# Stick-breaking attention values: transposed weights and value tiles split into float32r high and low halves, with a three-product matmul

A Trainium2 kernel in Tile, reviewed for correctness before it was run.

## The reference

~~~python
import jax, jax.numpy as jnp
from jax import lax
import numpy as np
D_MODEL = 1024
BATCH = 1
SEQ = 512
DEPTH = 2
RET_HEADS = 4
RET_DK = 128
RET_DV = 256
RET_QK = RET_HEADS * RET_DK
RET_V = RET_HEADS * RET_DV
RET_CHUNK = 128
ROPE_BASE = 10000.0
SB_HEADS = 8
SB_DH = 64
SB_W = SB_HEADS * SB_DH
SB_BLOCK = 128
FF = ((8 * D_MODEL + 3 * 256 - 1) // (3 * 256)) * 256
NORM_EPS = 1e-6
IN_SPLITS = (RET_QK, RET_QK, RET_V, RET_V, SB_W, SB_W, SB_W, D_MODEL, D_MODEL)
IN_COLS = sum(IN_SPLITS)
kernel_name = "hybrid_retention_stickbreaking_gated"
def _rmsnorm(x, g):
    x32 = x.astype(jnp.float32)
    y = x32 * lax.rsqrt(jnp.mean(x32 * x32, axis=-1, keepdims=True) + NORM_EPS)
    return (y * g.astype(jnp.float32)).astype(x.dtype)
def _split_cols(p):
    offs = np.cumsum(IN_SPLITS)[:-1].tolist()
    return jnp.split(p, offs, axis=-1)
def _rope(x):
    S, d = x.shape[1], x.shape[-1]
    half = d // 2
    pos = jnp.arange(S, dtype=jnp.float32)
    inv = 1.0 / (ROPE_BASE ** (jnp.arange(half, dtype=jnp.float32) / half))
    ang = pos[:, None] * inv[None, :]
    cos = jnp.cos(ang)[None, :, None, :]
    sin = jnp.sin(ang)[None, :, None, :]
    x32 = x.astype(jnp.float32)
    x1, x2 = x32[..., :half], x32[..., half:]
    return jnp.concatenate([x1 * cos - x2 * sin, x1 * sin + x2 * cos], axis=-1)
def _retention_chunkwise(q, k, v):
    B, S, H, DK = q.shape
    DV = v.shape[-1]
    C = RET_CHUNK
    N = S // C
    log_g = jnp.log1p(-jnp.exp2(-5.0 - jnp.arange(H, dtype=jnp.float32)))
    q = q.reshape(B, N, C, H, DK)
    k = k.reshape(B, N, C, H, DK)
    v = v.reshape(B, N, C, H, DV)
    i = jnp.arange(C, dtype=jnp.float32)
    diff = i[:, None] - i[None, :]
    dec = jnp.where(diff[None] >= 0,
                    jnp.exp(log_g[:, None, None] * jnp.maximum(diff, 0.0)[None]), 0.0)
    scores = jnp.einsum('bnihd,bnjhd->bnhij', q, k) * dec[None, None]
    o_intra = jnp.einsum('bnhij,bnjhe->bnihe', scores, v)
    k_dec = jnp.exp(log_g[:, None] * (C - 1.0 - i)[None, :])
    kv = jnp.einsum('bnjhd,hj,bnjhe->nbhde', k, k_dec, v)
    chunk_dec = jnp.exp(log_g * C)[None, :, None, None]
    def step(R, kv_n):
        return chunk_dec * R + kv_n, R
    _, R_prev = lax.scan(step, jnp.zeros((B, H, DK, DV), jnp.float32), kv)
    q_dec = jnp.exp(log_g[:, None] * (i + 1.0)[None, :])
    o_cross = jnp.einsum('bnihd,nbhde,hi->bnihe', q, R_prev, q_dec)
    return (o_intra + o_cross).reshape(B, S, H, DV)
def _head_norm(y):
    mu = jnp.mean(y, axis=-1, keepdims=True)
    var = jnp.mean(jnp.square(y - mu), axis=-1, keepdims=True)
    return (y - mu) * lax.rsqrt(var + NORM_EPS)
def _stick_breaking(q, k, v):
    B, S, H, d = q.shape
    scale = d ** -0.5
    outs = []
    for blk in range(S // SB_BLOCK):
        start, end = blk * SB_BLOCK, (blk + 1) * SB_BLOCK
        qb = q[:, start:end]
        kk = k[:, :end]
        vv = v[:, :end]
        z = jnp.einsum('bqhd,bkhd->bhqk', qb, kk).astype(jnp.float32) * scale
        q_pos = start + jnp.arange(SB_BLOCK)
        k_pos = jnp.arange(end)
        mask = (k_pos[None, :] < q_pos[:, None])[None, None]
        log_beta = jax.nn.log_sigmoid(z)
        log_one_minus = jnp.where(mask, jax.nn.log_sigmoid(-z), 0.0)
        suffix = lax.cumsum(log_one_minus, axis=3, reverse=True) - log_one_minus
        A = jnp.where(mask, jnp.exp(log_beta + suffix), 0.0)
        outs.append(jnp.einsum('bhqk,bkhd->bqhd', A.astype(v.dtype), vv))
    return jnp.concatenate(outs, axis=1)
def _mixer(h, w_in, w_ret_o, w_sb_o, w_out):
    B, S, _ = h.shape
    proj = jnp.einsum('bsd,df->bsf', h, w_in)
    rq, rk, rv, rg, sq, sk, sv, gr, gs = _split_cols(proj)
    rq = _rope(rq.reshape(B, S, RET_HEADS, RET_DK))
    rk = _rope(rk.reshape(B, S, RET_HEADS, RET_DK)) * (RET_DK ** -0.5)
    rv = rv.reshape(B, S, RET_HEADS, RET_DV).astype(jnp.float32)
    ret = _head_norm(_retention_chunkwise(rq, rk, rv)).reshape(B, S, RET_V).astype(h.dtype)
    ret = ret * jax.nn.silu(rg)
    ret = jnp.einsum('bsv,vd->bsd', ret, w_ret_o)
    sb = _stick_breaking(sq.reshape(B, S, SB_HEADS, SB_DH),
                         sk.reshape(B, S, SB_HEADS, SB_DH),
                         sv.reshape(B, S, SB_HEADS, SB_DH)).reshape(B, S, SB_W)
    sb = jnp.einsum('bsv,vd->bsd', sb, w_sb_o)
    merged = jax.nn.sigmoid(gr) * ret + jax.nn.sigmoid(gs) * sb
    return jnp.einsum('bsd,de->bse', merged, w_out)
def _swiglu(h, w_gate_up, w_down):
    gu = jnp.einsum('bsd,df->bsf', h, w_gate_up)
    g, u = gu[..., :FF], gu[..., FF:]
    return jnp.einsum('bsf,fd->bsd', jax.nn.silu(g) * u, w_down)
def setup_inputs(seed: int = 0) -> dict:
    key = jax.random.key(seed)
    ks = jax.random.split(key, 10)
    f32 = jnp.float32
    def w(k, shape, fan_in):
        return jax.random.normal(k, shape, f32) * (fan_in ** -0.5)
    return {
        "x": jax.random.normal(ks[0], (BATCH, SEQ, D_MODEL), f32),
        "norm_mix": 1.0 + 0.02 * jax.random.normal(ks[1], (DEPTH, D_MODEL), f32),
        "w_in": w(ks[2], (DEPTH, D_MODEL, IN_COLS), D_MODEL),
        "w_ret_o": w(ks[3], (DEPTH, RET_V, D_MODEL), RET_V),
        "w_sb_o": w(ks[4], (DEPTH, SB_W, D_MODEL), SB_W),
        "w_out": w(ks[5], (DEPTH, D_MODEL, D_MODEL), D_MODEL),
        "norm_ffn": 1.0 + 0.02 * jax.random.normal(ks[6], (DEPTH, D_MODEL), f32),
        "w_gate_up": w(ks[7], (DEPTH, D_MODEL, 2 * FF), D_MODEL),
        "w_down": w(ks[8], (DEPTH, FF, D_MODEL), FF),
        "norm_final": 1.0 + 0.02 * jax.random.normal(ks[9], (D_MODEL,), f32),
    }
def reference(x, norm_mix, w_in, w_ret_o, w_sb_o, w_out, norm_ffn, w_gate_up, w_down, norm_final):
    h = x
    for layer in range(DEPTH):
        hn = _rmsnorm(h, norm_mix[layer])
        h = h + _mixer(hn, w_in[layer], w_ret_o[layer], w_sb_o[layer], w_out[layer])
        hn = _rmsnorm(h, norm_ffn[layer])
        h = h + _swiglu(hn, w_gate_up[layer], w_down[layer])
    return _rmsnorm(h, norm_final)
_drawn_inputs = setup_inputs
def setup_inputs(seed=0):
    import zlib
    import numpy as np
    out = dict(_drawn_inputs(seed))
    spreads = {}
    factors = {'norm_ffn': 2.759, 'norm_final': 2.853}
    for name, (base, spread) in spreads.items():
        noise = np.random.default_rng([zlib.crc32(name.encode()), seed]).standard_normal(out[name].shape)
        drawn = base * np.exp(spread * noise) if base else spread * noise
        out[name] = __import__('jax').numpy.asarray(drawn.astype(out[name].dtype))
    for name, factor in factors.items():
        out[name] = (out[name] * factor).astype(out[name].dtype)
    return out
~~~

## The kernel before

This version passed the check below.

~~~python
from contextlib import ExitStack
import numpy as np
import concourse.bass as bass
import concourse.tile as tile
from concourse import mybir
from concourse._compat import with_exitstack
F32 = mybir.dt.float32
F32R = mybir.dt.float32r
I32 = mybir.dt.int32
BF16 = mybir.dt.bfloat16
AF = mybir.ActivationFunctionType
ALU = mybir.AluOpType
P = 128
D = 1024
T = 512
L = 2
KC = D // P
NT = T // P
RH, DK, DV = 4, 128, 256
SH, SD = 8, 64
FF = 2816
NF = FF // P
EPS = 1e-6
NEG = -1e30
ORDER = "S0 A0 B0 C0 S1 T0 A1 V0+B1 C1 S2 T1 A2 V1+B2 C2 S3 T2 A3 V2+B3 C3 -0 T3 V3"
DOWN = [(0, 8), (8, 15), (15, 22)]
class Trunk:
    def __init__(self, ctx, tc):
        self.tc, self.nc = tc, tc.nc
        pool = lambda name, bufs, **k: ctx.enter_context(tc.tile_pool(name=name, bufs=bufs, **k))
        self.const = pool("const", 1)
        self.xgp = pool("xgp", 1)
        self.wp = pool("wp", 3)
        self.low = pool("low", 17)
        self.rawp = pool("rawp", 3)
        self.res = pool("res", 1)
        self.sm = pool("sm", 2)
        self.slots = pool("slots", 37)
        self.psg = pool("psg", 4, space=bass.MemoryType.PSUM)
        self.psa = pool("psa", 4, space=bass.MemoryType.PSUM)
    def unit(self, src, n=1024):
        nc = self.nc
        raw = self.rawp.tile([P, 1024], F32, name="raw", tag="raw")
        with self.tc.issue_after(self.last_load):
            nc.sync.dma_start(out=raw[:, :n], in_=src)
        hi = self.wp.tile([P, 1024], F32R, name="whi", tag="whi")
        nc.scalar.activation(hi[:, :n], raw[:, :n], AF.Copy)
        lo = self.wp.tile([P, 1024], F32R, name="wlo", tag="wlo")
        nc.vector.tensor_tensor(out=lo[:, :n], in0=raw[:, :n], in1=hi[:, :n], op=ALU.subtract)
        return hi, lo
    def slot(self, name, dt=F32, low=False):
        return (self.low if low else self.slots).tile([P, T], dt, name=name, tag="low" if low else "slot")
    def bank(self):
        return self.psg.tile([P, T], F32, name="g", tag="g")
    def abank(self):
        return self.psa.tile([P, T], F32, name="a", tag="a")
    def mm3(self, out, ah, al, bh, bl, start, stop):
        mm = self.nc.tensor.matmul
        mm(out, lhsT=ah, rhs=bh, start=start, stop=False)
        mm(out, lhsT=ah, rhs=bl, start=False, stop=False)
        mm(out, lhsT=al, rhs=bh, start=False, stop=stop)
    def feature_tile(self, src, xs, ps=None, first=True, last=True, off=0):
        n = len(xs)
        hi, lo = self.unit(src, n * P) if not isinstance(src, tuple) else src
        if ps is None:
            ps = self.bank()
        for c, (xh, xl) in enumerate(xs):
            s = slice(off + c * P, off + (c + 1) * P)
            self.mm3(ps, hi[:, s], lo[:, s], xh, xl, first and c == 0, last and c == n - 1)
        return ps
    def token_tiles(self, srcs, xs, beside):
        ps = [self.bank() for _ in range(NT)]
        for u, src in enumerate(srcs):
            hi, lo = self.unit(src)
            for t in range(NT):
                for c in range(2):
                    xh, xl = xs[2 * u + c]
                    ts, s = slice(t * P, (t + 1) * P), slice(c * T, (c + 1) * T)
                    first, last = u == 0 and c == 0, u == KC // 2 - 1 and c == 1
                    self.mm3_swapped(ps[t], xh[:, ts], xl[:, ts], hi[:, s], lo[:, s], first, last)
            if u < len(srcs) - 1:
                beside()
        return ps
    def mm3_swapped(self, out, ah, al, bh, bl, start, stop):
        mm = self.nc.tensor.matmul
        mm(out, lhsT=ah, rhs=bh, start=start, stop=False)
        mm(out, lhsT=al, rhs=bh, start=False, stop=False)
        mm(out, lhsT=ah, rhs=bl, start=False, stop=stop)
    def rsqrt(self, v, new, on_act=False):
        nc = self.nc
        a, y = new("rs_a"), new("rs_y")
        yi = y.bitcast(I32)
        nc.vector.tensor_single_scalar(out=yi, in_=v.bitcast(I32), scalar=1, op=ALU.logical_shift_right)
        nc.vector.tensor_scalar(out=yi, in0=yi, scalar1=-1, scalar2=0x5F3759DF, op0=ALU.mult, op1=ALU.add)
        for _ in range(3):
            if on_act:
                nc.scalar.activation(a, y, AF.Square)
            else:
                nc.vector.tensor_tensor(out=a, in0=y, in1=y, op=ALU.mult)
            nc.vector.scalar_tensor_tensor(out=a, in0=a, scalar=-0.5, in1=v, op0=ALU.mult, op1=ALU.mult)
            nc.vector.scalar_tensor_tensor(out=y, in0=a, scalar=1.5, in1=y, op0=ALU.add, op1=ALU.mult)
        return y
    def rms_rows(self, acc, width, on_act=True):
        ps = self.abank()
        for i, part in enumerate(self.split(acc, "acc")):
            self.nc.tensor.matmul(ps, lhsT=self.onesr, rhs=part, start=i == 0, stop=i == 1)
        v = self.slot("rs_v")
        self.nc.vector.tensor_scalar(out=v, in0=ps, scalar1=1.0 / width, scalar2=EPS, op0=ALU.mult, op1=ALU.add)
        return self.rsqrt(v, self.slot, on_act)
    def rms_tokens(self, accs, width, ts=range(NT)):
        n = len(ts)
        ps = self.bank()
        for j, t in enumerate(ts):
            for i, acc in enumerate(accs):
                self.nc.tensor.matmul(ps[:, j : j + 1], lhsT=acc[:, t * P : (t + 1) * P], rhs=self.ones[:, 0:1], start=i == 0, stop=i == len(accs) - 1)
        v = self.sm.tile([P, NT], F32, name="rs_v", tag="rs_v")[:, :n]
        self.nc.vector.tensor_scalar(out=v, in0=ps[:, :n], scalar1=1.0 / width, scalar2=EPS, op0=ALU.mult, op1=ALU.add)
        return self.rsqrt(v, lambda name: self.sm.tile([P, NT], F32, name=name, tag=name)[:, :n])
    def start_norm(self, which):
        self.norm_col = which
        self.acc = None
        self.xs = []
    def feed(self, c, square=True):
        nc, x, g = self.nc, self.x[c], self.norms[:, self.norm_col * KC + c : self.norm_col * KC + c + 1]
        xh = self.xgp.tile([P, T], F32R, name=f"xh{c}", tag=f"xh{c}")
        nc.scalar.activation(xh, x, AF.Copy, scale=g)
        xl = self.xgp.tile([P, T], F32R, name=f"xl{c}", tag=f"xl{c}")
        nc.vector.scalar_tensor_tensor(out=xl, in0=x, scalar=g, in1=xh, op0=ALU.mult, op1=ALU.subtract)
        self.xs.append((xh, xl))
        if square:
            self.square(c)
    def load_start(self, xT, norms, wf):
        nc = self.nc
        self.first = {}
        self.tc.keep_in_program_order(nc.scalar.preload_act_table_set("natural_log_exp_and_others"))
        def load(t, src):
            self.last_load = self.tc.keep_in_program_order(nc.sync.dma_start(out=t, in_=src)).ins
        def half(i, k):
            raw, hi, lo = self.slot("raw"), self.slot("whi", F32R), self.slot("wlo", F32R)
            load(raw, wf[8 + i][:, k * T : (k + 1) * T])
            nc.scalar.activation(hi, raw, AF.Copy)
            nc.vector.tensor_tensor(out=lo, in0=raw, in1=hi, op=ALU.subtract)
            self.first[i, k] = hi, lo
        self.start_norm(0)
        nc.scalar.dma_start(out=self.norms, in_=norms)
        for c in range(KC):
            load(self.x[c], xT[c * P : (c + 1) * P, :])
            self.feed(c, square=False)
            if c % 4 == 0:
                half(0, c // 4)
                half(1, c // 4)
            elif c % 4 == 1:
                half(2, c // 4)
                half(3, c // 4)
        for c in range(KC):
            self.square(c)
    def first_tiles(self):
        ps = [self.bank() for _ in range(4)]
        for c, (xh, xl) in enumerate(self.xs):
            for i in range(4):
                hi, lo = self.first[i, c // 4]
                s = slice(c % 4 * P, (c % 4 + 1) * P)
                self.mm3(ps[i], hi[:, s], lo[:, s], xh, xl, c == 0, c == KC - 1)
            if c == 4:
                rb = self.rms_rows(self.acc, D, on_act=False)
        return ps, rb
    def square(self, c):
        nc, x = self.nc, self.x[c]
        if self.acc is None:
            self.acc = self.sm.tile([P, T], F32, name="acc", tag="acc", bufs=1)
            nc.scalar.activation(self.acc, x, AF.Square)
        else:
            sq = self.sm.tile([P, T], F32, name="sq", tag="sq", bufs=2)
            nc.scalar.activation(sq, x, AF.Square)
            nc.gpsimd.tensor_tensor(out=self.acc, in0=self.acc, in1=sq, op=ALU.add)
    def split(self, src, name, low=False):
        nc = self.nc
        h, l = self.slot(name + "_h", F32R, low), self.slot(name + "_l", F32R, low)
        nc.scalar.activation(h, src, AF.Copy)
        nc.vector.tensor_tensor(out=l, in0=src, in1=h, op=ALU.subtract)
        return h, l
    def mixer(self, wf, wt, wsb, wro, wout, tabs, dec):
        nc, xs, slot = self.nc, self.xs, self.slot
        if self.first:
            first, rb = self.first_tiles()
        else:
            first = [self.feature_tile(wf[8], xs)]
            rb = self.rms_rows(self.acc, D)
        def scaled(u, name):
            ps = self.feature_tile(wf[u], xs)
            t = slot(name)
            nc.vector.tensor_tensor(out=t, in0=ps, in1=rb, op=ALU.mult)
            return t
        s_q, s_k = [], []
        for i in range(4):
            ps = first[i] if i < len(first) else self.feature_tile(wf[8 + i], xs)
            t = slot("sq")
            if self.first:
                nc.scalar.activation(t, ps, AF.Copy)
                ps = t
            nc.vector.scalar_tensor_tensor(out=t, in0=ps, scalar=SD**-0.5, in1=rb, op0=ALU.mult, op1=ALU.mult)
            s_q.append(t)
        self.first = None
        for i in range(4):
            s_k.append(scaled(12 + i, "sk"))
        s_v = []
        cosr, sinr = slot("cosr"), slot("sinr")
        for i, t in enumerate((cosr, sinr)):
            nc.scalar.dma_start(out=t, in_=tabs[i])
            nc.vector.tensor_tensor(out=t, in0=t, in1=rb, op=ALU.mult)
        qk = {}
        def rope(which, pr):
            u = which * 4 + pr * 2
            a = self.feature_tile(wf[u], xs)
            beside()
            b = self.feature_tile(wf[u + 1], xs)
            t = [slot("rt") for _ in range(4)]
            for ti, (s, tab) in zip(t, ((a, cosr), (b, sinr), (a, sinr), (b, cosr))):
                nc.vector.tensor_tensor(out=ti, in0=s, in1=tab, op=ALU.mult)
            for j in range(2):
                dst, s = slot("qk"), slice(64 * j, 64 * j + 64)
                nc.vector.tensor_tensor(out=dst[0:64, :], in0=t[0][s, :], in1=t[1][s, :], op=ALU.subtract)
                nc.vector.tensor_tensor(out=dst[64:128, :], in0=t[2][s, :], in1=t[3][s, :], op=ALU.add)
                qk[which, 2 * pr + j] = dst
            beside()
        vc = {}
        def values(half):
            ps = self.token_tiles([wt[half * 4 + i] for i in range(4)], xs, beside)
            for t in range(NT):
                v, (h, l) = slot("v"), (slot("vc_h", F32R, True), slot("vc_l", F32R, True))
                vc[t, half] = h, l
                for j in range(2):
                    c = slice(j * DV, (j + 1) * DV)
                    s = self.sm.tile([P, 1], F32, name="vs", tag="vs")
                    nc.scalar.activation(v[:, c], ps[t][:, c], AF.Copy, scale=ytok[:, t : t + 1], accum_out=s)
                    m = self.sm.tile([P, 1], F32, name="vm", tag="vm")
                    nc.vector.tensor_single_scalar(out=m, in_=s, scalar=-1.0 / DV, op=ALU.mult)
                    nc.scalar.activation(h[:, c], v[:, c], AF.Identity, bias=m)
                    nc.vector.scalar_tensor_tensor(out=l[:, c], in0=v[:, c], scalar=m, in1=h[:, c], op0=ALU.add, op1=ALU.subtract)
        sbx = []
        if self.norm_col:
            self.tc.keep_in_program_order(nc.scalar.preload_act_table_set("natural_log_exp_and_others"))
        ops = {}
        def stacked(pr):
            q, k = s_q[pr], s_k[pr]
            ops[pr] = []
            for j in range(2):
                m, o = slice(64 * j, 64 * j + 64), slice(64 - 64 * j, 128 - 64 * j)
                qq, kk, kl = slot("qq", F32R), slot("kk", F32R), slot("kl", F32R)
                nc.scalar.activation(kk[m, :], k[m, :], AF.Copy)
                nc.scalar.activation(qq[m, :], q[m, :], AF.Copy)
                nc.vector.tensor_tensor(out=qq[o, :], in0=q[m, :], in1=qq[m, :], op=ALU.subtract)
                nc.scalar.activation(kk[o, :], k[m, :], AF.Copy)
                for r in (m, o):
                    nc.vector.tensor_tensor(out=kl[r, :], in0=k[m, :], in1=kk[m, :], op=ALU.subtract)
                ops[pr].append((qq, kk, kl))
        at, cx = {}, {}
        def stick_weights(pr, kind):
            for j in range(2):
                parts = {"A": [(3, 0)], "B": [(2, 0)], "C": [(1, 0), (0, 256)]}[kind]
                n = T if kind == "A" else T - P
                zb = self.abank()
                z = zb[:, :n]
                qq, kk, kl = ops[pr][j]
                for i, o in parts:
                    w, qs = (i + 1) * P, slice(i * P, (i + 1) * P)
                    u = max(w, 2 * P)
                    nc.tensor.matmul(zb[:, o : o + u], lhsT=qq[:, qs], rhs=kk[:, :u], start=True, stop=False, skip_group_check=True)
                    nc.tensor.matmul(zb[:, o : o + u], lhsT=qq[:, qs], rhs=kl[:, :u], start=False, stop=False, skip_group_check=True)
                    nc.tensor.matmul(z[:, o + w - P : o + w], lhsT=self.identb, rhs=self.maskb, start=False, stop=True, skip_group_check=True)
                    cx[pr, j, i] = (kind, j, o)
                w, s = slot("w")[:, :n], slot("z")[:, :n]
                nc.scalar.activation(w, z, AF.Abs)
                nc.scalar.activation(w, w, AF.Exp, scale=-1.0)
                nc.scalar.activation(w, w, AF.Ln, bias=1.0)
                nc.vector.scalar_tensor_tensor(out=w, in0=z, scalar=0.0, in1=w, op0=ALU.max, op1=ALU.add)
                keep = self.keep[kind == "C"][:, :n]
                nc.vector.tensor_tensor_scan(out=s[:, ::-1], data0=keep[:, ::-1], data1=w[:, ::-1], initial=0.0, op0=ALU.mult, op1=ALU.subtract)
                nc.vector.tensor_tensor(out=s, in0=z, in1=s, op=ALU.add)
                self.last_exp = nc.scalar.activation(s, s, AF.Exp).ins
                at[pr, kind, j] = s
        place = {}
        def stick_turn(pr):
            groups = [("K0", [(0, 0, 0)]), ("K1", [(1, 0, 0)]), ("L0", [(0, 1, 0), (0, 3, 384)]), ("L1", [(1, 1, 0), (1, 3, 384)]), ("M", [(0, 2, 0), (1, 2, 256)])]
            for name, parts in groups:
                ps, t = self.abank(), slot("at")
                for j, kb, o in parts:
                    for i in range(kb, NT):
                        kind, _, zo = cx[pr, j, i]
                        nc.tensor.transpose(out=ps[:, o + (i - kb) * P : o + (i - kb + 1) * P], in_=at[pr, kind, j][:, zo + kb * P : zo + (kb + 1) * P], identity=self.ident)
                    place[pr, j, kb] = t[:, o : o + (NT - kb) * P]
                if name[0] == "K":
                    nc.vector.tensor_copy(t, ps)
                else:
                    nc.scalar.activation(t, ps, AF.Copy)
        def stick_values(pr):
            o = self.abank()
            for kb in range(NT):
                for j in range(2):
                    h = 2 * pr + j
                    nc.tensor.matmul(o[64 * j : 64 * j + 64, kb * P :], lhsT=s_v[kb][:, h * SD : (h + 1) * SD], rhs=place[pr, j, kb], start=kb == 0, stop=kb == NT - 1)
            sbx.append(self.split(o, "sb"))
        ro, sqs = {}, []
        parts, ret = {}, {}
        def retention_split(h):
            parts[h] = [self.split(qk[i, h], "rqk") for i in range(2)]
        def retention_weights(h):
            q, k = qk[0, h], qk[1, h]
            (qh, ql), (kh, kl) = parts[h]
            at = ret[h] = []
            for j in range(NT):
                n, o = T - j * P, 0 if j < NT - 1 else P
                ps, ks = self.abank()[:, :n], slice(j * P, (j + 1) * P)
                if o:
                    nc.tensor.matmul(ps, lhsT=k[:, ks], rhs=q[:, j * P :], start=True, stop=True)
                else:
                    self.mm3(ps, kh[:, ks], kl[:, ks], qh[:, j * P :], ql[:, j * P :], True, True)
                a, ah, al = slot("sc"), slot("sc_h", F32R), slot("sc_l", F32R)
                nc.vector.tensor_tensor(out=a[:, o : o + n], in0=ps, in1=self.dec[h][:, :n], op=ALU.mult)
                if o:
                    nc.gpsimd.memset(a[:, :o], 0.0)
                ah, al, a = (t[:, : o + n] for t in (ah, al, a))
                nc.scalar.activation(ah, a, AF.Copy)
                nc.vector.tensor_tensor(out=al, in0=a, in1=ah, op=ALU.subtract)
                at.append((T - o - n, ah, al))
        def retention_values(h):
            sq2 = []
            for e in range(2):
                ps = self.abank()
                for j, (o, ah, al) in enumerate(ret[h]):
                    c = slice((h % 2) * DV + e * P, (h % 2) * DV + (e + 1) * P)
                    vh, vl = vc[j, h // 2]
                    self.mm3(ps[:, o:], vh[:, c], vl[:, c], ah, al, j == 0, j == NT - 1)
                o, s = slot("ro"), slot("rsq")
                nc.scalar.activation(o, ps, AF.Copy)
                nc.scalar.activation(s, ps, AF.Square)
                ro[2 * h + e] = o
                sq2.append(s)
            nc.gpsimd.tensor_tensor(out=sq2[0], in0=sq2[0], in1=sq2[1], op=ALU.add)
            sqs.append(sq2[0])
        def pieces():
            for steps in ORDER.split():
                for step in steps.split("+"):
                    kind, pr = step[0], int(step[1])
                    if kind == "S":
                        stacked(pr)
                    elif kind == "T":
                        stick_turn(pr)
                    elif kind == "V":
                        stick_values(pr)
                    elif kind in "ABC":
                        stick_weights(pr, kind)
                yield
        ytok = self.sm.tile([P, NT], F32, name="ytok", tag="ytok")
        ps = self.abank()
        for t in range(NT):
            nc.tensor.transpose(out=ps[:, t * P : (t + 1) * P], in_=rb[:, t * P : (t + 1) * P], identity=self.ident)
        nc.vector.tensor_copy(ytok, ps[:, ::P])
        todo = pieces()
        beside = lambda: next(todo, None)
        ps = self.token_tiles([wt[8 + i] for i in range(4)], xs, beside)
        for t in range(NT):
            v = slot("sv")
            nc.scalar.activation(v, ps[t], AF.Copy, scale=ytok[:, t : t + 1])
            s_v.append(v)
        beside()
        for which in range(2):
            for pr in range(2):
                rope(which, pr)
        for half in range(2):
            values(half)
            beside()
        retention_split(0)
        self.dec = [slot("dec") for _ in range(RH)]
        for h in range(RH):
            nc.scalar.dma_start(out=self.dec[h], in_=dec[h])
        rg, rbh, retx = [], [], []
        def gate(j):
            s = slot("sig")
            with self.tc.issue_after(self.last_exp):
                nc.scalar.activation(s, rg[j], AF.Sigmoid)
            nc.vector.tensor_tensor(out=ro[j], in0=ro[j], in1=rg[j], op=ALU.mult)
            nc.vector.tensor_tensor(out=s, in0=s, in1=rbh[j // 2], op=ALU.mult)
            nc.vector.tensor_tensor(out=ro[j], in0=ro[j], in1=s, op=ALU.mult)
            retx.append(self.split(ro[j], "rt", True))
        for h in range(RH):
            rg.append(scaled(16 + 2 * h, "rg"))
            beside()
            retention_weights(h)
            if h:
                rbh.append(self.rms_rows(sqs[h - 1], DV))
            rg.append(scaled(17 + 2 * h, "rg"))
            beside()
            retention_values(h)
            if h < RH - 1:
                retention_split(h + 1)
        sbo = []
        def attention_out(i, us):
            t = scaled(32 + i, "gs")
            with self.tc.issue_after(self.last_exp):
                nc.scalar.activation(t, t, AF.Sigmoid)
            ps = self.feature_tile(us, sbx, off=(i % 2) * T)
            nc.vector.tensor_tensor(out=t, in0=ps, in1=t, op=ALU.mult)
            sbo.append(t)
        for i in range(8):
            if i % 2 == 0:
                us = self.unit(wsb[i // 2])
            attention_out(i, us)
            if i == 1:
                rbh.append(self.rms_rows(sqs[3], DV))
            gate(i)
        mx = []
        for i in range(8):
            g = scaled(24 + i, "gr")
            nc.scalar.activation(g, g, AF.Sigmoid)
            ps = self.feature_tile(wro[i], retx)
            nc.vector.tensor_tensor(out=g, in0=ps, in1=g, op=ALU.mult)
            nc.vector.tensor_tensor(out=g, in0=g, in1=sbo[i], op=ALU.add)
            mx.append(self.split(g, "mx"))
        for i in range(8):
            ps = self.feature_tile(wout[i], mx)
            nc.vector.tensor_tensor(out=self.x[i], in0=self.x[i], in1=ps, op=ALU.add)
            if i == 0:
                self.start_norm(self.norm_col + 1)
            self.feed(i)
    def ffn(self, wgu, wdn, last):
        nc, xs, slot = self.nc, self.xs, self.slot
        ax = []
        for f in range(NF):
            g = self.feature_tile(wgu[2 * f], xs)
            if f == 0:
                rb = self.rms_rows(self.acc, D)
            gs = slot("g")
            nc.vector.tensor_tensor(out=gs, in0=g, in1=rb, op=ALU.mult)
            nc.scalar.activation(gs, gs, AF.Silu)
            u = self.feature_tile(wgu[2 * f + 1], xs)
            us = slot("u")
            nc.vector.tensor_tensor(out=us, in0=u, in1=rb, op=ALU.mult)
            nc.vector.tensor_tensor(out=us, in0=us, in1=gs, op=ALU.mult)
            ax.append(self.split(us, "a", f < 8))
        for i in range(KC - 1 if last else KC):
            ps = self.bank()
            for a, b in DOWN:
                self.feature_tile(wdn[i][:, a * P : b * P], ax[a:b], ps, a == 0, b == NF)
            nc.vector.tensor_tensor(out=self.x[i], in0=self.x[i], in1=ps, op=ALU.add)
            if i == 0:
                self.start_norm(self.norm_col + 1)
            if last:
                self.square(i)
                self.final_turn(i)
            else:
                self.feed(i)
        return ax
    def final_turn(self, c, lo=0, hi=T):
        nc = self.nc
        if c == 0:
            self.xt = [[self.slot("xt") for _ in range(2)] for _ in range(NT)]
        if c % 4 == 0:
            self.turned = [self.abank() for _ in range(NT)]
        xg = self.slot("xg")
        nc.scalar.activation(xg[:, lo:hi], self.x[c][:, lo:hi], AF.Copy, scale=self.norms[:, 4 * KC + c : 4 * KC + c + 1])
        for t in range(lo // P, hi // P):
            ps = self.turned[t]
            nc.tensor.transpose(out=ps[:, c % 4 * P : (c % 4 + 1) * P], in_=xg[:, t * P : (t + 1) * P], identity=self.ident)
            if c == 3:
                nc.vector.tensor_copy(self.xt[t][0], ps)
    def finish(self, wdn, ax, out):
        nc, c = self.nc, KC - 1
        units = [self.unit(wdn[c][:, a * P : b * P], (b - a) * P) for a, b in DOWN]
        for lo in (0, T // 2):
            hi = lo + T // 2
            ps = self.bank()[:, : T // 2]
            for (a, b), u in zip(DOWN, units):
                self.feature_tile(u, [(h[:, lo:hi], l[:, lo:hi]) for h, l in ax[a:b]], ps, a == 0, b == NF)
            x = self.x[c][:, lo:hi]
            nc.vector.tensor_tensor(out=x, in0=x, in1=ps, op=ALU.add)
            sq = self.slot("sq7")
            nc.scalar.activation(sq[:, lo:hi], x, AF.Square)
            self.final_turn(c, lo, hi)
            ts = range(lo // P, hi // P)
            y = self.rms_tokens([self.acc, sq], D, ts)
            for j, t in enumerate(ts):
                xt, rows = self.xt[t], slice(t * P, (t + 1) * P)
                nc.vector.tensor_scalar(out=xt[0], in0=xt[0], scalar1=y[:, j : j + 1], scalar2=None, op0=ALU.mult)
                nc.scalar.activation(xt[1], self.turned[t], AF.Copy, scale=y[:, j : j + 1])
                nc.sync.dma_start(out=out[rows, 0:T], in_=xt[0])
                nc.scalar.dma_start(out=out[rows, T:D], in_=xt[1])
    def run(self, xT, norms, tabs, dec, sqr, wf, wt, wsb, wro, wout, wgu, wdn, out):
        nc = self.nc
        c = lambda shape, name, dt=F32: self.const.tile(shape, dt, name=name)
        self.norms = c([P, 5 * KC], "norms")
        self.x = [self.res.tile([P, T], F32, name=f"x{i}") for i in range(KC)]
        self.ident, mask, self.ones = (c([P, P], n) for n in ("ident", "mask", "ones"))
        self.load_start(xT, norms, wf[0])
        for i, t in enumerate((self.ident, mask, self.ones)):
            with self.tc.issue_after(self.last_load):
                nc.sync.dma_start(out=t, in_=sqr[i])
        self.identb, self.maskb = (c([P, P], n, BF16) for n in ("identb", "maskb"))
        self.onesr = c([P, P], "onesr", F32R)
        nc.vector.tensor_copy(self.onesr, self.ones)
        nc.gpsimd.tensor_copy(self.identb, self.ident)
        nc.gpsimd.tensor_copy(self.maskb, mask)
        self.keep = []
        for i in range(2):
            t = c([P, T], f"keep{i}", BF16)
            nc.gpsimd.memset(t, 1.0)
            if i:
                nc.gpsimd.memset(t[:, 2 * P - 1 : 2 * P], 0.0)
            self.keep.append(t)
        for l in range(L):
            self.mixer(wf[l], wt[l], wsb[l], wro[l], wout[l], tabs, dec)
            ax = self.ffn(wgu[l], wdn[l], l == L - 1)
        self.finish(wdn[L - 1], ax, out)
@with_exitstack
def trunk(ctx, tc, *args):
    Trunk(ctx, tc).run(*args)
def _constants():
    half = DK // 2
    inv = np.float32(1.0) / (10000.0 ** (np.arange(half) / half)).astype(np.float32)
    ang = (inv[:, None] * np.arange(T, dtype=np.float32)[None, :]).astype(np.float64)
    tabs = np.stack([np.tile(f(ang), (2, 1)) for f in (np.cos, np.sin)])
    log_g = np.log1p(-np.exp2(-5.0 - np.arange(RH)))
    diff = np.arange(T)[None, :] - np.arange(P)[:, None]
    dec = np.exp(log_g[:, None, None] * np.maximum(diff, 0)[None]) * (diff >= 0)[None] * DK**-0.5
    i = np.arange(P)
    sqr = np.stack([np.eye(P), np.where(i[None, :] < i[:, None], 0.0, NEG), np.ones((P, P))])
    return {k: np.ascontiguousarray(v.astype(np.float32)) for k, v in dict(tabs=tabs, dec=dec, sqr=sqr).items()}
def _columns(w, cols):
    k = w.shape[1] // P
    t = w[:, :, cols].reshape(L, k, P, -1, P)
    return np.ascontiguousarray(t.transpose(0, 3, 2, 1, 4)).reshape(L, -1, P, k * P)
def _rows(w, lo, n):
    t = w[:, :, lo : lo + n].reshape(L, KC // 2, 2, P, n // T, T)
    return np.ascontiguousarray(t.transpose(0, 4, 1, 3, 2, 5)).reshape(L, -1, P, 2 * T)
def kernel(**inputs):
    import concourse.bacc as bacc
    from concourse.bass_utils import run_bass_kernel_spmd
    a = {k: np.asarray(v) for k, v in inputs.items()}
    w_in, wgu = a["w_in"], a["w_gate_up"]
    rope = []
    for base in (0, RH * DK):
        for pr in range(2):
            for half in range(2):
                for h in (2 * pr, 2 * pr + 1):
                    rope += list(range(base + h * DK + half * 64, base + h * DK + half * 64 + 64))
    r = lambda lo, n: list(range(lo, lo + n))
    feat = rope + r(3072, 512) + r(3584, 512) + r(2048, 1024) + r(4608, 1024) + r(5632, 1024)
    gu = [c for f in range(NF) for base in (0, FF) for c in r(base + f * P, P)]
    norms = np.stack([a["norm_mix"][0], a["norm_ffn"][0], a["norm_mix"][1], a["norm_ffn"][1], a["norm_final"]])
    arrays = {
        "xT": np.ascontiguousarray(a["x"][0].T),
        "norms": np.ascontiguousarray(norms.reshape(5, KC, P).transpose(2, 0, 1)).reshape(P, 5 * KC),
        **_constants(),
        "wf": _columns(w_in, feat),
        "wt": np.concatenate([_rows(w_in, 1024, 1024), _rows(w_in, 4096, 512)], 1),
        "wsb": np.ascontiguousarray(_columns(a["w_sb_o"], r(0, D)).reshape(L, 4, 2, P, T).transpose(0, 1, 3, 2, 4)).reshape(L, 4, P, 2 * T),
        "wro": _columns(a["w_ret_o"], r(0, D)),
        "wout": _columns(a["w_out"], r(0, D)),
        "wgu": _columns(wgu, gu),
        "wdn": _columns(a["w_down"], r(0, D)),
    }
    nc = bacc.Bacc("TRN2", target_bir_lowering=False, num_devices=1)
    args = [nc.dram_tensor(f"in_{k}", v.shape, F32, kind="ExternalInput").ap() for k, v in arrays.items()]
    args.append(nc.dram_tensor("out", (T, D), F32, kind="ExternalOutput").ap())
    with tile.TileContext(nc) as tc:
        trunk(tc, *args)
    res = run_bass_kernel_spmd(nc, [{f"in_{k}": v for k, v in arrays.items()}], core_ids=[0])
    return res.results[0]["out"][None]
~~~

## The change

The product of the stick-breaking weights with the values was the last large matmul of that branch in plain float32. The change splits each transposed weight bank, and each scaled value tile, into a float32r high part and a float32r remainder. Each block product then becomes three float32r products: high-high, high-low and low-high. The matmuls are issued so that the two heads of a pair alternate between the lower and upper 64 output partitions, with one accumulation group per head.

~~~diff
--- before.py
+++ after.py
@@ -282,24 +282,27 @@
         place = {}
         def stick_turn(pr):
             groups = [("K0", [(0, 0, 0)]), ("K1", [(1, 0, 0)]), ("L0", [(0, 1, 0), (0, 3, 384)]), ("L1", [(1, 1, 0), (1, 3, 384)]), ("M", [(0, 2, 0), (1, 2, 256)])]
             for name, parts in groups:
-                ps, t = self.abank(), slot("at")
+                ps = self.abank()
                 for j, kb, o in parts:
                     for i in range(kb, NT):
                         kind, _, zo = cx[pr, j, i]
                         nc.tensor.transpose(out=ps[:, o + (i - kb) * P : o + (i - kb + 1) * P], in_=at[pr, kind, j][:, zo + kb * P : zo + (kb + 1) * P], identity=self.ident)
-                    place[pr, j, kb] = t[:, o : o + (NT - kb) * P]
-                if name[0] == "K":
-                    nc.vector.tensor_copy(t, ps)
-                else:
-                    nc.scalar.activation(t, ps, AF.Copy)
+                th, tl = self.split(ps, "at")
+                for j, kb, o in parts:
+                    place[pr, j, kb] = [t[:, o : o + (NT - kb) * P] for t in (th, tl)]
         def stick_values(pr):
-            o = self.abank()
+            o, todo = self.abank(), []
             for kb in range(NT):
                 for j in range(2):
                     h = 2 * pr + j
-                    nc.tensor.matmul(o[64 * j : 64 * j + 64, kb * P :], lhsT=s_v[kb][:, h * SD : (h + 1) * SD], rhs=place[pr, j, kb], start=kb == 0, stop=kb == NT - 1)
+                    (vh, vl), (ah, al) = (t[:, h * SD : (h + 1) * SD] for t in s_v[kb]), place[pr, j, kb]
+                    ops = ((vh, ah), (vh, al), (vl, ah))
+                    for n, (v, a) in enumerate(ops):
+                        todo.append((kb, n, j, o[64 * j : 64 * j + 64, kb * P :], v, a))
+            for kb, n, j, out, v, a in sorted(todo, key=lambda x: x[:3]):
+                nc.tensor.matmul(out, lhsT=v, rhs=a, start=kb == 0 and n == 0, stop=kb == NT - 1 and n == 2)
             sbx.append(self.split(o, "sb"))
         ro, sqs = {}, []
         parts, ret = {}, {}
         def retention_split(h):
@@ -359,10 +362,11 @@
         todo = pieces()
         beside = lambda: next(todo, None)
         ps = self.token_tiles([wt[8 + i] for i in range(4)], xs, beside)
         for t in range(NT):
-            v = slot("sv")
-            nc.scalar.activation(v, ps[t], AF.Copy, scale=ytok[:, t : t + 1])
+            v, y = (slot("sv_h", F32R), slot("sv_l", F32R)), ytok[:, t : t + 1]
+            nc.scalar.activation(v[0], ps[t], AF.Copy, scale=y)
+            nc.vector.scalar_tensor_tensor(out=v[1], in0=ps[t], scalar=y, in1=v[0], op0=ALU.mult, op1=ALU.subtract)
             s_v.append(v)
         beside()
         for which in range(2):
             for pr in range(2):
~~~

## The check

The check is the build for the chip, then a run in the instruction-level simulator with its race detector on. The run must end, and the outputs must be finite and agree with the reference within bounds. The ways it can end:

A. it passes
B. a data race: two accesses to the same memory (SBUF, PSUM or DRAM) that nothing orders, a PSUM bank conflict among them
C. a semaphore race: a wait that different increments can meet, or an increment or clear that is not ordered with a wait and can change what the wait sees
D. deadlock or hang: instructions wait on each other for ever, whether the build finds the cycle, the simulator stops, or the run times out
E. NaN or inf turns up in an output or on the way
F. wrong values: finite, but they differ from the reference by more than the check allows
G. a read of memory that was never written or still holds another tile's data, or an access out of bounds
H. the build refuses the kernel: no space, an operand or instruction that the hardware rules do not allow, or a check of the builder such as low-precision accumulation
I. the chip stops the program with an error

## The review, before the run

**Flags and indices.** The sort key `(kb, n, j)` is unique. Each head starts once, at `kb == 0 and n == 0` over all 512 columns, and stops at `kb == 3, n == 2`. The heads own different quadrants of the bank, so neither start clears the other's bits. The local `ops` and `todo` in `stick_values` do not rebind the outer names. The generator unpacking yields `vh, vl` correctly.

**Initialisation and ordering.** Groups K, L and M each fill all 512 columns before `self.split(ps, "at")` reads them. The ScalarE copy and VectorE subtraction are ordered through `h`. Each VectorE instruction has only one PSUM input.

**Numerics.** Only the low-low product is dropped, as elsewhere in the kernel. The float32r operands are written as F32R tiles.

**Operand rules.** These are the first float32r matmuls with 64 stationary columns and an output at partition 64. The Trainium skill's PSUM page says float32r matmuls force the full column group, which fits poorly with `o[64:128]`. A refusal is possible, perhaps while the instruction is traced.

**Slots.** This place deserves the least trust. `self.slots = pool("slots", 37)` is unchanged. Value tiles now hold 8 slots instead of 4, and each `stick_turn` holds 10 instead of 5.

Earlier pressure resolves:
- After T1 the live set is rb 1, s_q and s_k 2, cos/sin 2, sv 8, qk 6, sb 2, ops 6, place 10 = 37, and four `rt` tiles come next.
- V1 needs no slot for its matmuls. Its bank follows the two A2 score banks, so three of the four `psa` banks suffice. Running V1 early frees ten slots.
- T2 also ends at 37: rb 1, sv 8, qk 8, sb 4, ops 6, place 10. V2 rescues it the same way.

Now take the entry to the `h = 0` retention trip, after `retention_split(0)` and the `dec` loads:
- rb: 1
- `sv_h`, `sv_l`: 8
- `qk`: 8
- three `sb` pairs: 6
- stick weights of pair 3 (A, B, C for two heads): 6
- `rqk` of head 0: 4
- `dec`: 4

That is 37, all live. The next first writes in code order are `rg` from `scaled(16 + 2 * h, "rg")`, then T3's K0 `at_h` and K0 `at_l`.

What can be freed without a slot:
- T3's transposes for K0, K1, L0 and L1 can run and fill all four `psa` banks.
- After L0 and L1 the two C tiles of pair 3 are dead, which gives two slots. The A and B tiles are still read by group M.
- `rg` takes one of the two slots and K0's `at_h` takes the other. K0's `at_l` has none.
- K0's bank is not released until the subtraction into `at_l` has read it, so M gets no bank and the four A and B tiles stay held.
- V3 needs all of pair 3's `place`, so `sv` stays held.
- `retention_weights(0)` queues behind M for banks and behind T3 for slots, so `rqk`, `qk` and `dec` stay held.
- `sb` and rb are read later still.

Nothing else ready releases a slot, so this is a cycle that is one slot short. The old code held 33 here and 34 with `rg`. Its five single `at` tiles, helped by the C releases, fit in 37.

**Other pools.** `low`, `wp`, `rawp` and `psg` demands are unchanged. SBUF size is unchanged, because F32R tiles are as wide as F32 tiles.

The main rival is a refusal of the float32r output at partition 64. If that check only comes after scheduling, the slot cycle is reported first.

Chances: A 6%, B 1%, C 1%, D 57%, E 1%, F 3%, G 1%, H 29%, I 1%.

Forecast: D

## The result

The version deadlocked.

~~~text
DeadlockException: Deadlock detected!
Tile a_2030 (needed by I-2031, InstMatmult from kernel.py::290) is waiting for a slot of tag 'a' (without tag= or offset=, a tile's tag is its name) of pool 'psa' (bufs=4); all of that tag's slots are held by a_1994, a_2003, a_2012, a_2021.
Tile at_l_2000 (needed by I-2002, InstTensorTensor from kernel.py::180) is waiting for a slot of tag 'slot' of pool 'slots' (bufs=37); all of that tag's slots are held by at_h_1999, dec_1953, dec_1954, dec_1955, dec_1956, qk_1143, qk_1146, qk_1282, qk_1285, qk_833, qk_836, qk_980, qk_983, rg_1992, rqk_h_1945, rqk_h_1949, rqk_l_1946, rqk_l_1950, rs_y_298, sb_h_1011, sb_h_1373, sb_h_1763, sb_l_1012, sb_l_1374, sb_l_1764, sv_h_697, sv_h_701, sv_h_705, sv_h_709, sv_l_698, sv_l_702, sv_l_706, sv_l_710, z_1687, z_1700, z_1772, z_1785.
Tile g_2453 (needed by I-2454, InstMatmult from kernel.py::59) is waiting for a slot of tag 'g' (without tag= or offset=, a tile's tag is its name) of pool 'psg' (bufs=4); all of that tag's slots are held by g_2084, g_2189, g_2283, g_2359.
Tile whi_2687 (needed by I-2688, InstActivation from kernel.py::47) is waiting for a slot of tag 'whi' (without tag= or offset=, a tile's tag is its name) of pool 'wp' (bufs=3); all of that tag's slots are held by whi_2449, whi_2525, whi_2619.
Tile raw_2827 (needed by I-2828, InstDMACopy from kernel.py::45) is waiting for a slot of tag 'raw' (without tag= or offset=, a tile's tag is its name) of pool 'rawp' (bufs=3); all of that tag's slots are held by raw_2685, raw_2691, raw_2748.
If the tiles on a line above must be live at the same time, raise bufs= for their tag or give some of them another tag.
  line 569, in kernel: with tile.TileContext(nc) as tc:
~~~

## The repair

A later version passed the same check. Against the failing version:

~~~diff
--- before.py
+++ after.py
@@ -22,20 +22,19 @@
 NF = FF // P
 EPS = 1e-6
 NEG = -1e30
-ORDER = "S0 A0 B0 C0 S1 T0 A1 V0+B1 C1 S2 T1 A2 V1+B2 C2 S3 T2 A3 V2+B3 C3 -0 T3 V3"
+ORDER = "S0 A0 B0 C0 S1 T0 U0+A1 V0+B1 C1 S2 T1 U1+A2 V1+B2 C2 S3 T2 U2+A3 V2+B3 C3 -0 T3 U3 V3"
 DOWN = [(0, 8), (8, 15), (15, 22)]
 class Trunk:
     def __init__(self, ctx, tc):
         self.tc, self.nc = tc, tc.nc
         pool = lambda name, bufs, **k: ctx.enter_context(tc.tile_pool(name=name, bufs=bufs, **k))
         self.const = pool("const", 1)
-        self.xgp = pool("xgp", 1)
         self.wp = pool("wp", 3)
-        self.low = pool("low", 17)
+        self.low = pool("low", 33)
         self.rawp = pool("rawp", 3)
         self.res = pool("res", 1)
         self.sm = pool("sm", 2)
-        self.slots = pool("slots", 37)
+        self.slots = pool("slots", 39)
         self.psg = pool("psg", 4, space=bass.MemoryType.PSUM)
         self.psa = pool("psa", 4, space=bass.MemoryType.PSUM)
     def unit(self, src, n=1024):
@@ -122,9 +121,9 @@
         self.xs = []
     def feed(self, c, square=True):
         nc, x, g = self.nc, self.x[c], self.norms[:, self.norm_col * KC + c : self.norm_col * KC + c + 1]
-        xh = self.xgp.tile([P, T], F32R, name=f"xh{c}", tag=f"xh{c}")
+        xh = self.slot("xh", F32R, True)
         nc.scalar.activation(xh, x, AF.Copy, scale=g)
-        xl = self.xgp.tile([P, T], F32R, name=f"xl{c}", tag=f"xl{c}")
+        xl = self.slot("xl", F32R, True)
         nc.vector.scalar_tensor_tensor(out=xl, in0=x, scalar=g, in1=xh, op0=ALU.mult, op1=ALU.subtract)
         self.xs.append((xh, xl))
         if square:
@@ -266,42 +265,40 @@
                     w, qs = (i + 1) * P, slice(i * P, (i + 1) * P)
                     u = max(w, 2 * P)
                     nc.tensor.matmul(zb[:, o : o + u], lhsT=qq[:, qs], rhs=kk[:, :u], start=True, stop=False, skip_group_check=True)
-                    nc.tensor.matmul(zb[:, o : o + u], lhsT=qq[:, qs], rhs=kl[:, :u], start=False, stop=False, skip_group_check=True)
-                    nc.tensor.matmul(z[:, o + w - P : o + w], lhsT=self.identb, rhs=self.maskb, start=False, stop=True, skip_group_check=True)
+                    nc.tensor.matmul(zb[:, o : o + u], lhsT=qq[:, qs], rhs=kl[:, :u], start=False, stop=True, skip_group_check=True)
                     cx[pr, j, i] = (kind, j, o)
                 w, s = slot("w")[:, :n], slot("z")[:, :n]
                 nc.scalar.activation(w, z, AF.Abs)
                 nc.scalar.activation(w, w, AF.Exp, scale=-1.0)
                 nc.scalar.activation(w, w, AF.Ln, bias=1.0)
                 nc.vector.scalar_tensor_tensor(out=w, in0=z, scalar=0.0, in1=w, op0=ALU.max, op1=ALU.add)
-                keep = self.keep[kind == "C"][:, :n]
-                nc.vector.tensor_tensor_scan(out=s[:, ::-1], data0=keep[:, ::-1], data1=w[:, ::-1], initial=0.0, op0=ALU.mult, op1=ALU.subtract)
+                for i, o in parts:
+                    e = o + (i + 1) * P
+                    keep = self.keep[:, T - (i + 1) * P :]
+                    nc.vector.tensor_tensor_scan(out=s[:, o:e][:, ::-1], data0=keep[:, ::-1], data1=w[:, o:e][:, ::-1], initial=NEG, op0=ALU.mult, op1=ALU.subtract)
                 nc.vector.tensor_tensor(out=s, in0=z, in1=s, op=ALU.add)
                 self.last_exp = nc.scalar.activation(s, s, AF.Exp).ins
                 at[pr, kind, j] = s
         place = {}
-        def stick_turn(pr):
-            groups = [("K0", [(0, 0, 0)]), ("K1", [(1, 0, 0)]), ("L0", [(0, 1, 0), (0, 3, 384)]), ("L1", [(1, 1, 0), (1, 3, 384)]), ("M", [(0, 2, 0), (1, 2, 256)])]
-            for name, parts in groups:
-                ps = self.abank()
+        def stick_turn(pr, second):
+            groups = [("M", [(0, 2, 0), (1, 2, 256)]), ("L0", [(0, 1, 0), (0, 3, 384)]), ("L1", [(1, 1, 0), (1, 3, 384)]), ("K0", [(0, 0, 0)]), ("K1", [(1, 0, 0)])]
+            for name, parts in groups[3:] if second else groups[:3]:
+                ps, t = self.abank(), slot("at")
                 for j, kb, o in parts:
                     for i in range(kb, NT):
                         kind, _, zo = cx[pr, j, i]
                         nc.tensor.transpose(out=ps[:, o + (i - kb) * P : o + (i - kb + 1) * P], in_=at[pr, kind, j][:, zo + kb * P : zo + (kb + 1) * P], identity=self.ident)
-                th, tl = self.split(ps, "at")
-                for j, kb, o in parts:
-                    place[pr, j, kb] = [t[:, o : o + (NT - kb) * P] for t in (th, tl)]
+                    place[pr, j, kb] = t[:, o : o + (NT - kb) * P]
+                if name[0] == "K":
+                    nc.vector.tensor_copy(t, ps)
+                else:
+                    nc.scalar.activation(t, ps, AF.Copy)
         def stick_values(pr):
-            o, todo = self.abank(), []
+            o = self.abank()
             for kb in range(NT):
                 for j in range(2):
                     h = 2 * pr + j
-                    (vh, vl), (ah, al) = (t[:, h * SD : (h + 1) * SD] for t in s_v[kb]), place[pr, j, kb]
-                    ops = ((vh, ah), (vh, al), (vl, ah))
-                    for n, (v, a) in enumerate(ops):
-                        todo.append((kb, n, j, o[64 * j : 64 * j + 64, kb * P :], v, a))
-            for kb, n, j, out, v, a in sorted(todo, key=lambda x: x[:3]):
-                nc.tensor.matmul(out, lhsT=v, rhs=a, start=kb == 0 and n == 0, stop=kb == NT - 1 and n == 2)
+                    nc.tensor.matmul(o[64 * j : 64 * j + 64, kb * P :], lhsT=s_v[kb][:, h * SD : (h + 1) * SD], rhs=place[pr, j, kb], start=kb == 0, stop=kb == NT - 1)
             sbx.append(self.split(o, "sb"))
         ro, sqs = {}, []
         parts, ret = {}, {}
@@ -347,8 +344,8 @@
                     kind, pr = step[0], int(step[1])
                     if kind == "S":
                         stacked(pr)
-                    elif kind == "T":
-                        stick_turn(pr)
+                    elif kind in "TU":
+                        stick_turn(pr, kind == "U")
                     elif kind == "V":
                         stick_values(pr)
                     elif kind in "ABC":
@@ -363,9 +360,8 @@
         beside = lambda: next(todo, None)
         ps = self.token_tiles([wt[8 + i] for i in range(4)], xs, beside)
         for t in range(NT):
-            v, y = (slot("sv_h", F32R), slot("sv_l", F32R)), ytok[:, t : t + 1]
-            nc.scalar.activation(v[0], ps[t], AF.Copy, scale=y)
-            nc.vector.scalar_tensor_tensor(out=v[1], in0=ps[t], scalar=y, in1=v[0], op0=ALU.mult, op1=ALU.subtract)
+            v = slot("sv")
+            nc.scalar.activation(v, ps[t], AF.Copy, scale=ytok[:, t : t + 1])
             s_v.append(v)
         beside()
         for which in range(2):
@@ -413,14 +409,16 @@
             if i == 1:
                 rbh.append(self.rms_rows(sqs[3], DV))
             gate(i)
-        mx = []
+        gr, mx = [], []
         for i in range(8):
-            g = scaled(24 + i, "gr")
-            nc.scalar.activation(g, g, AF.Sigmoid)
+            gr.append(scaled(24 + i, "gr"))
+            nc.scalar.activation(gr[i], gr[i], AF.Sigmoid)
+        for i in range(8):
+            g = gr[i]
             ps = self.feature_tile(wro[i], retx)
             nc.vector.tensor_tensor(out=g, in0=ps, in1=g, op=ALU.mult)
             nc.vector.tensor_tensor(out=g, in0=g, in1=sbo[i], op=ALU.add)
-            mx.append(self.split(g, "mx"))
+            mx.append(self.split(g, "mx", True))
         for i in range(8):
             ps = self.feature_tile(wout[i], mx)
             nc.vector.tensor_tensor(out=self.x[i], in0=self.x[i], in1=ps, op=ALU.add)
@@ -494,23 +492,16 @@
         c = lambda shape, name, dt=F32: self.const.tile(shape, dt, name=name)
         self.norms = c([P, 5 * KC], "norms")
         self.x = [self.res.tile([P, T], F32, name=f"x{i}") for i in range(KC)]
-        self.ident, mask, self.ones = (c([P, P], n) for n in ("ident", "mask", "ones"))
+        self.ident, self.ones = (c([P, P], n) for n in ("ident", "ones"))
         self.load_start(xT, norms, wf[0])
-        for i, t in enumerate((self.ident, mask, self.ones)):
+        for i, t in enumerate((self.ident, self.ones)):
             with self.tc.issue_after(self.last_load):
                 nc.sync.dma_start(out=t, in_=sqr[i])
-        self.identb, self.maskb = (c([P, P], n, BF16) for n in ("identb", "maskb"))
         self.onesr = c([P, P], "onesr", F32R)
         nc.vector.tensor_copy(self.onesr, self.ones)
-        nc.gpsimd.tensor_copy(self.identb, self.ident)
-        nc.gpsimd.tensor_copy(self.maskb, mask)
-        self.keep = []
-        for i in range(2):
-            t = c([P, T], f"keep{i}", BF16)
-            nc.gpsimd.memset(t, 1.0)
-            if i:
-                nc.gpsimd.memset(t[:, 2 * P - 1 : 2 * P], 0.0)
-            self.keep.append(t)
+        self.keep = c([P, T], "keep", BF16)
+        nc.gpsimd.memset(self.keep, 1.0)
+        nc.gpsimd.affine_select(out=self.keep, in_=self.keep, pattern=[[-1, T]], base=T - P - 1, channel_multiplier=1, compare_op=ALU.not_equal, fill=0.0)
         for l in range(L):
             self.mixer(wf[l], wt[l], wsb[l], wro[l], wout[l], tabs, dec)
             ax = self.ffn(wgu[l], wdn[l], l == L - 1)
@@ -526,8 +517,7 @@
     log_g = np.log1p(-np.exp2(-5.0 - np.arange(RH)))
     diff = np.arange(T)[None, :] - np.arange(P)[:, None]
     dec = np.exp(log_g[:, None, None] * np.maximum(diff, 0)[None]) * (diff >= 0)[None] * DK**-0.5
-    i = np.arange(P)
-    sqr = np.stack([np.eye(P), np.where(i[None, :] < i[:, None], 0.0, NEG), np.ones((P, P))])
+    sqr = np.stack([np.eye(P), np.ones((P, P))])
     return {k: np.ascontiguousarray(v.astype(np.float32)) for k, v in dict(tabs=tabs, dec=dec, sqr=sqr).items()}
 def _columns(w, cols):
     k = w.shape[1] // P
~~~

## Which parts matter

Each of these was run through the same check:

- only the part of the repair at lines 38 to 270 (from `self.slots = pool("slots", 37)`) of the failing version: deadlocked ("DeadlockException: Deadlock detected! / Tile whi_1825 (needed by I-1826, InstActivation from kernel.py::47) is waiting for a slot of tag 'whi' (without tag= or offset=, a tile's tag is its name) of pool 'wp' (bufs=3); all of that tag's slots are held by whi_1630, whi_1684, whi_1767. / Tile raw_2151 (needed by I-2152, InstDMACopy from kernel.py::45) is waiting for a slot of tag 'raw' (without tag= or offset=, a tile's tag is its name) of pool 'rawp' (bufs=3); all of that tag's slots are held by raw_1823, raw_1929, raw_2046.")
- only the part of the repair at lines 366 to 419 (from `v, y = (slot("sv_h", F32R), slot("sv_l", F32R)), ytok[:, t : t + 1]`) of the failing version: was refused by the build ("IndexError: too many indices for AP: access pattern is 1-dimensional, but 2 were indexed /   line 363, in <lambda>: beside = lambda: next(todo, None) /   line 353, in pieces: stick_values(pr)")
- the repair without its part at lines 277 to 286 (from `keep = self.keep[kind == "C"][:, :n]`) of the failing version: was refused by the build ("IndexError: too many indices for AP: access pattern is 1-dimensional, but 2 were indexed /   line 81, in token_tiles: beside() /   line 358, in <lambda>: beside = lambda: next(todo, None)")

## Why

**Fault.** The change doubles two sets of tiles in one pool and leaves `self.slots = pool("slots", 37)` alone. The four value tiles become eight (`slot("sv_h", F32R), slot("sv_l", F32R)`). The five transposed-weight tiles of a turn become ten (`th, tl = self.split(ps, "at")`).

**Where it stops.** `beside()` is called 4 times around the `s_v` tiles, 8 times in `rope` and 8 times in the `values` loop. The 21st call, after the first `rg` of `h = 0`, is therefore T3. The slots live just before that `rg` are:
- rb 1
- `sv` 8
- `qk` 8
- `sb` 6
- stick weights of pair 3: 6
- `rqk` 4
- `dec` 4

That is 37. In code order the next tiles include `rg_1992`, K0's bank `a_1994`, `at_h_1999`, `at_l_2000`, the K1, L0 and L1 banks `a_2003`, `a_2012` and `a_2021`, and then M's bank `a_2030`.

The transposes of K0 to L1 fill all four `psa` banks. After L0 and L1 both C tiles are dead. Their two slots go to `rg_1992` and `at_h_1999`, and the message lists only four `z` tiles. `at_l_2000` then waits for a slot. The A and B tiles would supply it, but their last readers are M's transposes, later in the code. M waits for a bank, and K0's bank `a_1994`, earlier in the code, is held until the subtraction I-2002 has written `at_l_2000`. That closes the cycle. The waits for `g`, `whi` and `raw` belong to later matmuls and weight loads that queue behind it.

**One more slot would not do.** Without pair 3's weights, 32 slots are held (including `rg`), and V3 needs all ten `at` tiles. With 38 or 39 slots, M runs and frees four tiles. The turn then stops at L1's tiles, because L1 and M still hold two banks. That leaves room for two of the three score matmuls that read `rqk`. By this count 40 is the least that gets past T3 (not run). The pools add up to about 203 KiB per partition, and the Trainium skill's SBUF page gives about 208 KiB usable, so three more 2 KiB slots would probably not fit (not run).

**Repair.** It withdraws the change. `t = slot("at")`, the plain `nc.tensor.matmul(... rhs=place[pr, j, kb] ...)` and `v = slot("sv")` return to the earlier form. The kernel before, which has that form with 37 slots, passed. These lines therefore suffice, and they remove the shortage rather than silence the check. The finer split of the values is given up.

Raising the pool to 39 also eases the pressure. Cutting the turn into T and U changes when tiles are held: the K groups now come last, so the weights stay live until U. Whether the repaired version needs either was not run. The `keep` scan, the mask removal, the `gr` loop and the move of `xh`, `xl` and `mx` into `low` do not touch this cycle.

**Runs of parts.**
- Lines 38 to 270 alone still deadlocked, with `wp` and `raw` in the printed message. That part raises `slots` to 39 but also puts 16 `xh`/`xl` tiles into `low`, which still has 17 slots while `vc` needs 16. It does not isolate the extra slots.
- Lines 366 to 419 alone gave an IndexError in `stick_values`: the value tiles and the code that unpacks them must change together.
- The repair without lines 277 to 286 also gave an IndexError, which fits `self.keep[kind == "C"][:, :n]` still treating `keep` as a list. It says nothing about slots.

**Not settled.** The float32r matmuls with output at partition 64 were traced without a refusal, since the build reached the scheduling. No run shows whether a later step would have accepted them.

## On a chip

No harm on a chip: the exception is raised at build, on leaving `with tile.TileContext(nc) as tc:`, so no program exists to run. The objection is still real, because the slots and banks that the code asks for cannot be handed out in the order in which the code first writes them. This rests on the tool message and the code.

## The review in hindsight

The review forecast D and named the cycle. The deciding step was the census at the entry to the `h = 0` retention trip: "That is 37, all live", followed by giving the two freed C slots to `rg` and K0's `at_h`. The message lists exactly those holders, with `at_l_2000` and M's bank `a_2030` among the waiters.

The phrase "a cycle that is one slot short" holds for the first wait, but the review stops counting there. Its own list leaves 32 held tiles once pair 3's weights are gone, and V3 needs ten `at` tiles. Carrying the count past K0, with one or two slots added, shows the turn stopping again at L1. A reader who took the phrase as the size of the fix would try 38.

The 29% was mostly on a refusal of the float32r output at partition 64. A refusal while the instructions were traced did not happen, since the build reached the scheduling. A later one is neither confirmed nor refuted: the deadlock came first, and the repair removes those matmuls.

## What to carry to other kernels

When a change replaces one tile by a high and low pair, recount the pool at its fullest point, with every tile that is live across it, and not only at the changed lines. Follow two pools together: here a PSUM bank could be freed only by writing an SBUF slot, and that slot only by a transpose that needed the bank. After finding the first blocked tile, continue the count with slots added, since the first shortage need not be the whole shortage, and check the larger pool against the SBUF left.
